# A change to a kernel

A Trainium2 kernel in Tile for eight cores. Each change is traced through the code before it is run; then its result is given, and at the end why.

## The inputs

From the reference program:

~~~python
D_MODEL = 1024
BATCH = 1
SEQ = 2048
DEPTH = 1
N_MEM = 256
HEAD_DIM = 64
SB_HEADS = 6
DSA_HEADS = 6
MEM_HEADS = 4
SB_W = SB_HEADS * HEAD_DIM
DSA_W = DSA_HEADS * HEAD_DIM
MEM_W = MEM_HEADS * HEAD_DIM
MIX_W = SB_W + DSA_W + MEM_W
KV_RANK = 128
IDX_HEADS = 8
IDX_DIM = 32
TOPK_MAX = 256
N_BUCKETS = 32
MAX_DISTANCE = 128
BLOCK_Q = 128
RMS_EPS = 1e-6
IN_SPLITS = (SB_W, SB_W, SB_W, SB_W,
             DSA_W, KV_RANK, DSA_W, IDX_HEADS * IDX_DIM, IDX_DIM, IDX_HEADS,
             MEM_W, MEM_W)
IN_COLS = sum(IN_SPLITS)
kernel_name = "hymba_sb_dsa_mem_hybrid"
_drawn_inputs = setup_float32
def setup_float32(seed: int = 0) -> dict:
    key = jax.random.key(0)
    ks = jax.random.split(key, 12)
    f32 = jnp.float32
    x = jax.random.normal(ks[0], (BATCH, SEQ, D_MODEL), f32)
    mem = jax.random.normal(ks[1], (BATCH, N_MEM, D_MODEL), f32)
    pre_norm_g = 1.0 + 0.05 * jax.random.normal(ks[2], (DEPTH, D_MODEL), f32)
    post_norm_g = 1.0 + 0.05 * jax.random.normal(ks[3], (DEPTH, D_MODEL), f32)
    w_in = jax.random.normal(ks[4], (DEPTH, D_MODEL, IN_COLS), f32) * D_MODEL ** -0.5
    w_uk = jax.random.normal(ks[5], (DEPTH, KV_RANK, DSA_HEADS, HEAD_DIM), f32) * KV_RANK ** -0.5
    w_uv = jax.random.normal(ks[6], (DEPTH, KV_RANK, DSA_HEADS, HEAD_DIM), f32) * KV_RANK ** -0.5
    kv_norm_g = 1.0 + 0.05 * jax.random.normal(ks[7], (DEPTH, KV_RANK), f32)
    w_mem_kv = jax.random.normal(ks[8], (DEPTH, D_MODEL, 2 * MEM_W), f32) * D_MODEL ** -0.5
    w_out = jax.random.normal(ks[9], (DEPTH, MIX_W, D_MODEL), f32) * MIX_W ** -0.5
    rel_bias = 0.5 * jax.random.normal(ks[10], (N_BUCKETS, DSA_HEADS), f32)
    return {"x": x, "mem": mem, "pre_norm_g": pre_norm_g, "post_norm_g": post_norm_g,
            "w_in": w_in, "w_uk": w_uk, "w_uv": w_uv, "kv_norm_g": kv_norm_g,
            "w_mem_kv": w_mem_kv, "w_out": w_out, "rel_bias": rel_bias}
def setup_float32(seed=0):
    import zlib
    import numpy as np
    out = dict(_drawn_inputs(seed))
    spreads = {}
    factors = {'kv_norm_g': 4.053}
    for name, (base, spread) in spreads.items():
        noise = np.random.default_rng([zlib.crc32(name.encode()), seed]).standard_normal(out[name].shape)
        drawn = base * np.exp(spread * noise) if base else spread * noise
        out[name] = __import__('jax').numpy.asarray(drawn.astype(out[name].dtype))
    for name, factor in factors.items():
        out[name] = (out[name] * factor).astype(out[name].dtype)
    return out
def setup_inputs():
    return {k: jnp.asarray(v).astype(jnp.bfloat16) for k, v in setup_float32(0).items()}
~~~

## The kernel

This version passes the check below. Parts that the changes do not touch are left out, as marked.

~~~python
import contextlib
import math
import numpy as np
import ml_dtypes
import concourse.bass as bass
import concourse.tile as tile
from concourse import mybir
from concourse.alu_op_type import AluOpType as A
AF = mybir.ActivationFunctionType
F32 = mybir.dt.float32
BF = mybir.dt.bfloat16
FH = mybir.dt.float16
FR = mybir.dt.float32r
PSUM = bass.MemoryType.PSUM
DRAM = bass.MemoryType.DRAM
ET = mybir.EngineType
D = 1024
S = 2048
NQ = 256
HD = 64
EPS = 1e-6
TOPK = 256
N_COARSE = 7
N_FINE = 10
C_SBQ, C_SBK, C_SBV, C_SBG = 0, 384, 768, 1152
C_DQ, C_CKV, C_DG, C_IQ, C_IK, C_IW, C_MQ, C_MG = 1536, 1920, 2048, 2432, 2688, 2720, 2728, 2984
NCOL = 3240
def input_shard_spec():
    return {"w_mem_kv": (None, None, ("core_a", "core_b", "hbm"))}
def _bucket(n):
    n = np.maximum(n, 0)
    nf = np.maximum(n, 1).astype(np.float32)
    large = 16 + (np.log(nf / np.float32(16)) / np.float32(math.log(8.0)) * np.float32(16)).astype(np.int32)
    return np.where(n < 16, n, np.minimum(large, 31))
def _consts():
    bf = ml_dtypes.bfloat16
    p = np.arange(128)
    ident = np.eye(128, dtype=np.float32)
    tri = -(p[:, None] >= p[None, :]).astype(np.float32)
    sel = np.zeros((128, 16), np.float32)
    sel[p, p % 16] = 1.0
    hl = ((p % 32) >= 16).astype(np.float32)[:, None]
# ... lines 43 to 65 left out
def kernel(tc, ins, outs):
# ... lines 67 to 76 left out
    for j in range(16):
        noff.append(noff[-1] + nn[j])
    NT = noff[16]
    pid = nc.sync.partition_id()
    evs = [0]
    def evac(out_, in_, scale=None):
        evs[0] += 1
        if evs[0] % 2:
            if scale is None:
                return nc.vector.tensor_copy(out_, in_)
            else:
                return nc.vector.tensor_scalar(out_, in_, scale, None, A.mult)
        else:
            return nc.scalar.activation(out_, in_, AF.Copy, scale=1.0 if scale is None else scale)
    def held(on, f, *args, **kw):
        one = f(*args, **kw)
        for o in on if isinstance(on, list) else [on]:
            tc.add_manual_dep(one.ins, o.ins.name, mybir.DependencyInfo(
                mybir.DependencyClass.Sync, mybir.DependencyReason.DATA), reason="held")
        return one
    stack = contextlib.ExitStack()
    with stack:
        per = stack.enter_context(tc.tile_pool(name="per", bufs=1))
        tmp = stack.enter_context(tc.tile_pool(name="tmp", bufs=2))
        rl = stack.enter_context(tc.tile_pool(name="rl", bufs=6))
        ov = stack.enter_context(tc.tile_pool(name="ov", bufs=1))
        ps = stack.enter_context(tc.tile_pool(name="ps", bufs=1, space=PSUM))
        def bank(shape, dt, nm, b):
            return ps.tile(shape, dt, name=nm, offset=2048 * b)
        MSG = 768 + 256 + 256 + 256 + 128
        com = per.tile([128, 336], BF, name="com")
        core = per.tile([128, 1056], BF, name="core")
        Qa = per.tile([128, 6, 256], BF, name="Qa")
        msgall = per.tile([128, 8, MSG], BF, name="msgall")
        qlat = per.tile([128, 6, 256], BF, name="qlat")
        mqT = per.tile([128, 2, 256], BF, name="mqT")
        gate = per.tile([128, 8, 256], BF, name="gate")
        mix = per.tile([128, 8, 256], BF, name="mix")
        iq4 = per.tile([128, 4, 8, 16], FR, name="iq4")
        identh = per.tile([128, 128], FH, name="identh")
        Wall = per.tile([128, 16, 32], FH, name="Wall")
        Dt = per.tile([128, 6, 32], BF, name="Dt")
        ones = per.tile([128, 64], BF, name="ones")
        zer = per.tile([128, 512], BF, name="zer")
        wuv = per.tile([128, 6, 64], BF, name="wuv")
        rstd = per.tile([128, 4], F32, name="rstd")
        mhalf = per.tile([128, 1], F32, name="mhalf")
        kvg = per.tile([128, 2], F32, name="kvg")
        hl = per.tile([128, 1], F32, name="hl")
        preg = per.tile([128, 8], BF, name="preg")
        pregf = per.tile([128, 8], F32, name="pregf")
        kvgb = per.tile([128, 1], BF, name="kvgb")
        rb = per.tile([32, 6], BF, name="rb")
        rb31 = per.tile([32, 6], BF, name="rb31")
        rbd = per.tile([32, 6], BF, name="rbd")
        ss = per.tile([128, 4], F32, name="ss")
        css = per.tile([128, 2], F32, name="css")
        am = per.tile([128, 8], F32, name="am")
        ident, tri, selc = com[:, 0:128], com[:, 128:256], com[:, 256:272]
        Mq, sbm, sb01 = core[:, 0:1024], core[:, 1024:1040], core[:, 1040:1056]
        ejb = com[:, 288:336]
        o_ = [0]
        def place(nbytes):
            a = o_[0]
            o_[0] += (nbytes + 31) // 32 * 32
            return a
        O_WQ = place(32768)
        O_WK = place(14336)
        O_WI = place(4736)
        O_XKT = place(4096)
        O_XQ = place(4096)
        O_MEM = place(4096)
        O_MT = place(4096)
        O_WM = place(2048)
        O_MSG = place(3328)
        O_KT = place(1536)
        O_IK = place(1024)
        place(256)
        O_XQT = place(4096)
        O_WU = place(4096)
        O_KE = place(12288)
        O_KO = place(12288)
        O_IKA = place(8192)
        O_S = place(12288)
        O_SB = place(6144)
        O_J = place(6144)
        def ovt(shape, dt, nm, off):
            return ov.tile(shape, dt, name=nm, offset=off)
        wq = ovt([128, 8, 2048], BF, "wq", O_WQ)
        wk = ovt([128, 8, 896], BF, "wk", O_WK)
        wi_ = ovt([128, 8, 296], BF, "wi_", O_WI)
        xkT = ovt([128, 8, 256], FH, "xkT", O_XKT)
        xq = ovt([128, 2, 1024], BF, "xq", O_XQ)
        xqT = ovt([128, 8, 256], FH, "xqT", O_XQT)
# ... lines 171 to 173 left out
        msg = ovt([128, MSG], BF, "msg", O_MSG)
# ... lines 175 to 179 left out
        KE = ovt([128, 3, 2048], BF, "KE", O_KE)
        KO = ovt([128, 3, 2048], BF, "KO", O_KO)
        ikall = ovt([128, 8, 256], FR, "ikall", O_IKA)
        xk = ovt([128, 2, 1024], BF, "xk", O_S)
        jks = [ovt([128, 1024], BF, f"jk{i}", O_J + 2048 + 2048 * i) for i in range(2)]
# ... lines 185 to 210 left out
        nc.vector.memset(Wall[:].rearrange("p g m -> p (g m)").bitcast(F32), 0.0)
        nc.vector.memset(Qa[:].rearrange("p h q -> p (h q)").bitcast(F32), 0.0)
        nc.vector.tensor_copy(hl[:], com[:, 272:273])
        nc.vector.tensor_copy(pregf[:], preg[:])
        lastn = [None, None]
        def normT(src, i0, xt):
            for a in range(2):
                jk = jks[a]
                nc.scalar.activation(jk[:], src[:, a, :], AF.Square, accum_out=ss[:, i0 + a:i0 + a + 1])
                ms = tmp.tile([128, 1], F32, tag="ms", name="ms")
                nc.vector.tensor_scalar(ms[:], ss[:, i0 + a:i0 + a + 1], 1.0 / D, EPS, A.mult, A.add)
                lastn[0] = nc.gpsimd.tensor_tensor(rstd[:, i0 + a:i0 + a + 1], ms[:], mhalf[:, 0:1], A.pow)
                xn = xns[a]
                nc.vector.tensor_scalar(xn[:], src[:, a, :], rstd[:, i0 + a:i0 + a + 1], None, A.mult)
                pt = bank([128, 8, 128], FH, "pt", 2 + a)
                for k in range(8):
                    nc.tensor.transpose(pt[:, k, :], xn[:, k * 128:(k + 1) * 128], identh[:])
                lastn[1] = nc.vector.tensor_tensor(
                    xt[:, :, a * 128:(a + 1) * 128], pt[:],
                    pregf[:].unsqueeze(2).broadcast_to([128, 8, 128]), A.mult)
        pai = [0]
        def pa(early=0):
            pai[0] += 1
            b = (pai[0] % 2, (0, 1, 4, 5, 6, 7)[pai[0] % 6], 2)[early]
            return bank([128, 512], F32, f"pa{pai[0]}", b)
        def projT(xt, lhs, outp):
            for k in range(8):
                nc.tensor.matmul(outp, lhs(k), xt[:, k, :], start=(k == 0), stop=(k == 7))
        normT(xk, 0, xkT)
        nc.gpsimd.tensor_copy(wxk[:].rearrange("p k (c d) -> p k c d", c=4),
                              wi_[:, :, 256:288].unsqueeze(2).broadcast_to([128, 8, 4, 32]))
        pk = pa(True)
        projT(xkT, lambda k: wxk[:, k, :], pk[:, 0:256])
        e_ik = evac(ik[:], pk[:, 0:256])
        held(e_ik, nc.sync.dma_start, wq[:, :, 0:384], wi[:, :, C_SBQ:C_SBK])
        held(e_ik, nc.sync.dma_start, core[:], core_d[bass.ds(pid, 1), :, :].rearrange("a p c -> p (a c)"))
        normT(xq, 2, xqT)
        nc.gpsimd.tensor_copy(wxw[:].rearrange("p k (h q) -> p k h q", q=16),
                              wi_[:, :, 288:296].unsqueeze(3).broadcast_to([128, 8, 8, 16]))
        with tc.issue_after(lastn[0].ins):
            for T_, t, r in ((KE, 0, 96), (KE, 2, 96), (KE, 1, 64), (KO, 0, 32), (KO, 2, 32), (KO, 1, 0)):
                nc.gpsimd.memset(T_[r:r + 32, t, :].bitcast(F32), 0.0)
        with tc.issue_after(lastn[1].ins):
            for T_, t, r in ((KE, 1, 96), (KE, 2, 64), (KO, 0, 0), (KO, 1, 32), (KO, 2, 0)):
                nc.vector.tensor_copy(T_[r:r + 32, t, :], KE[64:96, 0, :])
        for i in range(2):
            pk = pa(True)
            projT(xqT, lambda k: wi_[:, k, 128 * i:128 * i + 128], pk[:, 0:256])
            pv4 = pk[:, 0:256].rearrange("p (g r q) -> p g r q", r=4, q=16)
            for hh in range(4):
# ... lines 261 to 267 left out
        pk = pa(True)
# ... lines 269 to 271 left out
        pk = pa(True)
# ... lines 273 to 280 left out
        for t in range(3):
            pk = pa(True)
            projT(xkT, lambda k: wk[:, k, 128 * t:128 * t + 128], pk[:, 0:256])
            e_kt = evac(kT[:, t, :], pk[:, 0:256])
        held(e_kt, nc.sync.dma_start, wq[:, :, 768:1152], wi[:, :, C_DQ:C_CKV])
        held(e_kt, nc.sync.dma_start, wuk[:], ins["w_uk"][0].rearrange("r h d -> r (h d)"))
        held(e_kt, nc.sync.dma_start, wuvr[:], ins["w_uv"][0].rearrange("r h d -> r (h d)"))
        held(e_kt, nc.sync.dma_start, kvgb[:], ins["kv_norm_g"][0].rearrange("(p o) -> p o", o=1),
                          allow_slow_non_contiguous=True)
        held(e_kt, nc.sync.dma_start, wq[:, :, 1536:2048], wi[:, :, C_MQ:NCOL])
        held(e_kt, nc.sync.dma_start, wq[:, :, 384:768], wi[:, :, C_SBG:C_DQ])
        held(e_kt, nc.sync.dma_start, wq[:, :, 1152:1536], wi[:, :, C_DG:C_IQ])
        with tc.collective(replica_groups=groups,
                           shared_outs=[ikall[:], KE[0:64, :, :], KO[64:128, :, :], msgall[:]], sems=4) as cc:
# ... lines 295 to 300 left out
            cc.wait_inc(s0, n0, acquire=[ikall[:]])
            cc.wait_inc(s1, n1, acquire=[KE[0:64, :, :]])
            cc.wait_inc(s2, n2, acquire=[KO[64:128, :, :]])
            mV = msg[:, 0:768].rearrange("p (a c) -> p a c", a=2)
            mC = msg[:, 768:1024].rearrange("p (a c) -> p a c", a=2)
            mCT = msg[:, 1024:1280]
            mMT = msg[:, 1280:1536]
            for a in range(2):
                pk = pa(True)
                for k in range(8):
                    nc.tensor.matmul(pk[:], xkT[:, k, a * 128:(a + 1) * 128], wk[:, k, 384:896],
                                     start=(k == 0), stop=(k == 7))
                evac(mV[:, a, :], pk[:, 0:384])
                jk = jks[a]
                nc.scalar.activation(jk[:, 0:128], pk[:, 384:512], AF.Square, accum_out=css[:, a:a + 1])
                ms = tmp.tile([128, 1], F32, tag="ms", name="ms")
                nc.vector.tensor_scalar(ms[:], css[:, a:a + 1], 1.0 / 128, EPS, A.mult, A.add)
                rs = tmp.tile([128, 1], F32, tag="rs", name="rs")
                nc.gpsimd.tensor_tensor(rs[:], ms[:], mhalf[:, 0:1], A.pow)
                nc.vector.tensor_scalar(mC[:, a, :], pk[:, 384:512], rs[:], None, A.mult)
            pt = bank([128, 8, 128], BF, "ptc", 2)
            for a in range(2):
                nc.tensor.transpose(pt[:, a, :], mC[:, a, :], ident)
            nc.vector.tensor_copy(mCT, pt[:, 0:2, :].rearrange("p a c -> p (a c)"))
            for t in range(3):
                pk = pa(2)
                projT(xqT, lambda k: wq[:, k, 128 * t:128 * t + 128], pk[:, 0:256])
                nc.vector.tensor_scalar(Qa[0:64, 2 * t, :], pk[0:64, 0:256], 0.125, None, A.mult)
                nc.scalar.activation(Qa[64:128, 2 * t + 1, :], pk[64:128, 0:256], AF.Copy, scale=0.125)
            s_t = [ovt([128, 1024], F32, "s0", O_S), ovt([128, 2048], F32, "s1", O_S + 4096)]
            sb_t = [ovt([128, 1024], BF, "sb0", O_SB), ovt([128, 2048], BF, "sb1", O_SB + 2048)]
            pdi = [0]
            def scores(qt, kc, ci):
                sps = bank([128, 512], F32, f"sps{ci}", (3, 0)[ci % 2])
                full = 128 * (8 * qt + 1) >= 512 * (kc + 1)
                if not full:
                    nc.tensor.matmul(sps[:], zer[:, 0:128], zer[:, 0:512], start=True, stop=False,
                                     skip_group_check=True)
                for gb in range(2):
                    rts = []
                    for r in range(4):
                        g = qt * 8 + gb * 4 + r
                        lim = min(512, 128 * (g + 1) - 512 * kc)
                        if lim <= 0:
                            continue
                        pdi[0] += 1
                        pd = bank([128, 512], F32, f"pd{pdi[0]}", (4, 5, 6, 7, 1)[pdi[0] % 5])
                        rhs = ikall[32 * r:32 * r + 32, 2 * kc:2 * kc + 2, :].rearrange("p a k -> p (a k)")
                        nc.tensor.matmul(pd[:, 0:lim], iq4[32 * r:32 * r + 32, g // 4, :, :].rearrange("p h q -> p (h q)"),
                                         rhs[:, 0:lim], start=True, stop=True, tile_position=(32 * r, 0))
                        rt = rl.tile([128, 512], FH, tag="rt", name="rt")
                        if pdi[0] % 5 in (0, 2):
                            ev = nc.vector.tensor_scalar(rt[:, 0:lim], pd[:, 0:lim], 0.0, None, A.max)
                        else:
                            ev = nc.scalar.activation(rt[:, 0:lim], pd[:, 0:lim], AF.Relu)
                        rts.append((g, r, lim, rt, ev))
                    for g, r, lim, rt, ev in rts:
                        held([x[4] for x in rts], nc.tensor.matmul, sps[32 * r:32 * r + 32, 0:lim], Wall[:, g, :], rt[:, 0:lim],
                                         start=(full and gb == 0), stop=False, skip_group_check=True,
                                         tile_position=(0, 32 * r))
                nc.vector.tensor_reduce(am[:, ci:ci + 1], sps[:], mybir.AxisListType.X, A.max,
                                        apply_absolute_value=True)
                dst = s_t[qt][:, kc * 512:kc * 512 + 512]
                kk = kc - 2 * qt
                if kk >= 0:
                    nc.vector.tensor_tensor(dst, sps[:], Mq[:, kk * 512:kk * 512 + 512], A.add)
                else:
                    nc.scalar.activation(dst, sps[:], AF.Copy)
                nc.scalar.activation(sb_t[qt][:, kc * 512:kc * 512 + 512], dst, AF.Copy)
            for ci, (qt, kc) in enumerate(((0, 0), (0, 1), (1, 0), (1, 1), (1, 2), (1, 3))):
                scores(qt, kc, ci)
            for a in range(2):
                pt = bank([128, 8, 128], BF, f"ptm{a}", 2)
                for k in range(8):
                    nc.tensor.transpose(pt[:, k, :], memx[:, a, k * 128:(k + 1) * 128], ident)
                nc.scalar.activation(mT[:, :, a * 128:(a + 1) * 128], pt[:], AF.Copy)
            nc.gpsimd.tensor_copy(wm[:, :, 1, :], wm[:, :, 0, :])
            pk = pa(True)
            projT(mT, lambda k: wm[:, k, :, :].rearrange("p a c -> p (a c)"), pk[:, 0:256])
            evac(mMT, pk[:, 0:256])
            pk = pa(True)
            for a in range(2):
                for k in range(8):
                    nc.tensor.matmul(pk[:, a * 64:a * 64 + 64], mT[:, k, a * 128:(a + 1) * 128], wm[:, k, 0, :],
                                     start=(k == 0), stop=(k == 7))
            e_msg = evac(msg[:, 1536:1664], pk[:, 0:128])
            n3 = cc.remote_dma_broadcast_einops(msgall[:], msg[:], remote_sem=s3, repeat="R p k -> S p R k")
            cc.wait_inc(s3, n3, acquire=[msgall[:]])
        def KQ(h):
            return (KE if h % 2 == 0 else KO), h // 2, 64 * (h % 2)
        def Vk(j, c0, c1):
            return msgall[:, j // 2, (j % 2) * 384 + c0:(j % 2) * 384 + c1]
        SP = ovt([128, 6, NT], BF, "SP", O_WK)
        for j in range(16):
            n, o = nn[j], noff[j]
            for e in range(2):
                pz = bank([128, 3, 256], F32, f"pza{e}", 4 + 2 * e)
                for t in range(3):
                    h = 2 * t + e
                    K, tt, r = KQ(h)
                    nc.tensor.matmul(pz[:, t, 0:n], K[:, tt, j * 128:(j + 1) * 128], Qa[:, h, 16 * j:256],
                                     start=True, stop=True, skip_group_check=True)
                spv = SP[:].rearrange("p (t e) n -> p t e n", e=2)[:, :, e, o:o + n]
                last_sp = nc.scalar.activation(spv, pz[:, :, 0:n], AF.Softplus)
            nc.gpsimd.tensor_tensor(SP[:, :, o:o + 16], SP[:, :, o:o + 16],
                                    sb01.unsqueeze(1).broadcast_to([128, 6, 16]), A.mult)
        tc_after = tc.issue_after(last_sp.ins)
        nc.vector.tensor_copy(kvg[:, 0:1], kvgb[:])
        nc.vector.tensor_scalar(kvg[:, 1:2], kvg[:, 0:1], 0.125, None, A.mult)
        nc.vector.tensor_scalar(wuv[:].rearrange("p h d -> p (h d)"), wuvr[:], kvg[:, 0:1], None, A.mult)
        pt = bank([128, 8, 128], BF, "ptu", 2)
        for t in range(3):
            nc.tensor.transpose(pt[:, t, :], wuk[:, t * 128:(t + 1) * 128], ident)
        nc.vector.tensor_copy(wukT[:], pt[:, 0:3, :])
        for t in range(3):
            pk = pa(2)
            projT(xqT, lambda k: wq[:, k, 768 + 128 * t:768 + 128 * t + 128], pk[:, 0:256])
            dq = tmp.tile([128, 256], BF, tag="dq", name="dq")
            evac(dq[:], pk[:, 0:256])
            for e in range(2):
                pq = pa(2)
                nc.tensor.matmul(pq[:, 0:256], wukT[64 * e:64 * e + 64, t, :], dq[64 * e:64 * e + 64, :],
                                 start=True, stop=True)
                nc.vector.tensor_scalar(qlat[:, 2 * t + e, :], pq[:, 0:256], kvg[:, 1:2], None, A.mult)
        for t in range(2):
            pk = pa(2)
            projT(xqT, lambda k: wq[:, k, 1536 + 128 * t:1536 + 128 * t + 128], pk[:, 0:256])
            evac(mqT[:, t, :], pk[:, 0:256], scale=0.125)
        with tc_after:
            pc = bank([128, 2, 256], F32, "pc", 3)
            pos = {0: (2, 0), 2: (3, 0), 1: (0, 0), 3: (1, 0), 4: (2, 1), 5: (0, 1)}
            started = set()
            for j in range(16):
                n, o = nn[j], noff[j]
                for h in range(6):
                    c, s = pos[h]
                    held(last_sp, nc.tensor.matmul, pc[32 * c:32 * c + 32, s, 16 * j:256],
                         ejb[:, 16 - j:48 - j], SP[:, h, o:o + n],
                         start=(c not in started), stop=False, skip_group_check=True,
                         tile_position=(0, 32 * c))
                    started.add(c)
            for h in range(6):
                c, s = pos[h]
                sl = slice(32 * c, 32 * c + 32)
                th = tmp.tile([128, 256], BF, tag="th", name="th")
                nc.vector.tensor_copy(th[sl, :], pc[sl, s, :])
                t2 = tmp.tile([128, 256], BF, tag="t2", name="t2")
                nc.vector.tensor_scalar(t2[sl, :], th[sl, :], hl[sl, :], None, A.mult)
                nc.vector.tensor_tensor(Qa[sl, h, :], pc[sl, s, :], t2[sl, :], A.subtract)
            sm = per.tile([128, 64], F32, name="sm")
            sc = iter(range(64))
            def col():
                i = next(sc)
                return sm[:, i:i + 1]
            L = [1024, 2048]
            junk = [ovt([128, 1024], BF, "junk0", O_J), ovt([128, 2048], BF, "junk1", O_J + 2048)]
            sh_t = [ovt([128, 1024], FH, "sh0", O_SB), ovt([128, 2048], FH, "sh1", O_SB + 2048)]
            W, mid, cnt, stp, hw, rhw, nb, midf = [[col() for _ in range(2)] for _ in range(8)]
            for q in range(2):
                a0, a1 = (0, 2) if q == 0 else (2, 6)
                nc.vector.tensor_reduce(W[q], am[:, a0:a1], mybir.AxisListType.X, A.max)
                nc.vector.tensor_scalar(W[q], W[q], 1.0001, 1e-20, A.mult, A.add)
                nc.vector.memset(mid[q], 0.0)
                nc.vector.memset(midf[q], 1.02)
            def step(q, src, m, width, last):
                nc.vector.tensor_scalar(junk[q][:], src, m, 0.0, A.is_ge, A.add, accum_out=cnt[q])
                nc.vector.tensor_scalar(stp[q], cnt[q], float(TOPK), 1.0 if last else 0.5, A.is_ge, A.subtract)
                nc.vector.scalar_tensor_tensor(m, stp[q], width, m, A.mult, A.add)
            wid = per.tile([128, 2, N_COARSE], F32, name="wid")
            for q in range(2):
                for i in range(N_COARSE):
                    nc.vector.tensor_scalar(wid[:, q, i:i + 1], W[q], 0.5 ** i, None, A.mult)
                nc.vector.tensor_scalar(hw[q], W[q], 0.5 ** N_COARSE + 0.5 ** 8.9, None, A.mult)
                nc.vector.reciprocal(rhw[q], hw[q])
# ... lines 475 to 484 left out
            for t in (6, 7, 0, 1, 2, 3, 4, 5):
# ... lines 486 to 488 left out
                tg = tmp.tile([128, 256], F32, tag="tg", name="tg")
# ... lines 490 to 492 left out
            for m in range(2):
                pl = bank([128, 4, 256], F32, "plm", 0)
                for h in range(4):
                    r = 64 * (h % 2)
                    nc.tensor.matmul(pl[:, 2 * (h % 2) + h // 2, :],
                                     msgall[r:r + 64, h, 1280 + m * 128:1280 + m * 128 + 128],
                                     mqT[r:r + 64, h // 2, :], start=True, stop=True, skip_group_check=True)
                nc.scalar.activation(pm_[:, m, :, :], pl[:], AF.Exp)
            po2 = bank([128, 2, 256], F32, "po2", 2)
            ls2 = bank([128, 2, 256], F32, "ls2", 3)
            sto = set()
            for m in range(2):
                for h in range(4):
                    e = h % 2
                    vv = msgall[:, 4 + h, 1536 + m * 64:1536 + m * 64 + 64]
                    nc.tensor.matmul(po2[64 * e:64 * e + 64, h // 2, :], vv, pm_[:, m, 2 * (h % 2) + h // 2, :],
                                     start=(e not in sto), stop=False, skip_group_check=True)
                    nc.tensor.matmul(ls2[64 * e:64 * e + 64, h // 2, :], ones[:], pm_[:, m, 2 * (h % 2) + h // 2, :],
                                     start=(e not in sto), stop=False, skip_group_check=True)
                    sto.add(e)
            rl2 = ovt([128, 2, 256], F32, "rl2", O_IKA + 4096)
            nc.vector.reciprocal(rl2[:], ls2[:])
            nc.vector.scalar_tensor_tensor(rl2[:], rl2[:], 0.5, gate[:, 6:8, :], A.mult, A.mult)
            nc.vector.tensor_tensor(mix[:, 6:8, :], po2[:], rl2[:], A.mult)
            po = bank([128, 3, 256], F32, "po", 0)
            stp_ = set()
            for j in range(16):
                n, o = nn[j], noff[j]
                for e in range(2):
                    pz = bank([128, 3, 256], F32, f"pzb{e}", 4 + 2 * e)
                    for t in range(3):
                        h = 2 * t + e
                        K, tt, r = KQ(h)
                        nc.tensor.matmul(pz[:, t, 0:n], K[:, tt, j * 128:(j + 1) * 128], Qa[:, h, 16 * j:256],
                                         start=(t != 1), stop=False, skip_group_check=True)
                    for t in range(3):
                        h = 2 * t + e
                        nc.tensor.matmul(pz[:, t, 0:n], tri, SP[:, h, o:o + n], start=False, stop=True,
                                         skip_group_check=True)
                    spv = SP[:].rearrange("p (t e) n -> p t e n", e=2)[:, :, e, o:o + n]
                    last_b = nc.scalar.activation(spv, pz[:, :, 0:n], AF.Exp)
                nc.vector.tensor_tensor(SP[:, :, o:o + 16], SP[:, :, o:o + 16],
                                        sbm.unsqueeze(1).broadcast_to([128, 6, 16]), A.min)
            for j in range(16):
                n, o = nn[j], noff[j]
                for t in range(3):
                    for e in range(2):
                        h = 2 * t + e
                        key = (t // 2, e)
                        held(last_b, nc.tensor.matmul, po[64 * e:64 * e + 64, t, 16 * j:256],
                                         Vk(j, 64 * h, 64 * h + 64), SP[:, h, o:o + n], start=(key not in stp_), stop=False,
                                         skip_group_check=True)
                        stp_.add(key)
            for t in range(3):
                nc.vector.scalar_tensor_tensor(mix[:, t, :], po[:, t, :], 0.5, gate[:, t, :], A.mult, A.mult)
            PP = ovt([128, 6, NT], BF, "PP", O_WQ)
            for j in range(16):
                n, o = nn[j], noff[j]
                nbw = min(32, n)
                cT = msgall[:, j // 2, 1024 + (j % 2) * 128:1024 + (j % 2) * 128 + 128]
                for u in range(2):
                    pl = bank([128, 3, 256], F32, f"pl{u}", 4 + 2 * u)
                    for i in range(3):
                        nc.tensor.matmul(pl[:, i, 0:n], cT, qlat[:, 3 * u + i, 16 * j:256],
                                         start=(i != 1), stop=False, skip_group_check=True)
                    nc.tensor.matmul(pl[:, 0:2, 0:nbw], ident, Dt[:, 3 * u:3 * u + 2, 0:nbw],
                                     start=False, stop=True, skip_group_check=True)
                    nc.tensor.matmul(pl[:, 2, 0:nbw], ident, Dt[:, 3 * u + 2, 0:nbw],
                                     start=False, stop=True, skip_group_check=True)
                    nc.scalar.activation(PP[:, 3 * u:3 * u + 3, o:o + n], pl[:, :, 0:n], AF.Exp)
            wo = ovt([128, 8, 1024], BF, "wo", O_MEM)
            nc.sync.dma_start(wo[:], ins["w_out"][0].rearrange("(k p) c -> p k c", p=128))
            postg = ovt([128, 1024], BF, "postg", O_WQ + 26112)
            nc.sync.dma_start(postg[:], ins["post_norm_g"][0:1, :].partition_broadcast(128))
            xq2 = ovt([128, 2, 1024], BF, "xq2", O_WQ + 28160)
            nc.sync.dma_start(xq2[:], xs[:, bass.ds(pid, 1), :].rearrange("(a p) e d -> p a (e d)", p=128))
            maskT = ovt([128, 16, 256], BF, "maskT", O_XQT)
            yb = ovt([128, 2, 1024], BF, "yb", O_SB)
            yall = ovt([128, 2, 8, 1024], BF, "yall", O_KE)
            ppv = PP[:]
            for q in range(2):
                nc.vector.tensor_scalar(junk[q][:], sh_t[q][:], midf[q], None, A.is_ge)
                for b in range(q + 1):
                    pm = bank([128, 8, 128], BF, "pm", 2 + b)
                    for jj in range(8):
                        j = b * 8 + jj
                        nc.tensor.transpose(pm[:, jj, :], junk[q][:, j * 128:(j + 1) * 128], ident)
                    for e in range(2):
                        evac(maskT[:, b * 8:b * 8 + 8, q * 128 + 64 * e:q * 128 + 64 * e + 64]
                             .rearrange("p j (r c) -> p j r c", c=16),
                             pm[:].rearrange("p j (r e c) -> p j r e c", e=2, c=16)[:, :, :, e, :])
            for q in range(2):
# ... lines 585 to 629 left out
                s1 = tmp.tile([128, 1], F32, tag="ms", name="s1")
                nc.scalar.activation(jk[:], py[:], AF.Square, accum_out=s1[:])
                s1b = tmp.tile([128, 1], F32, tag="s1b", name="s1b")
                nc.vector.tensor_scalar(s1b[:], s1[:], 1.0 / D, EPS, A.mult, A.add)
                s2 = tmp.tile([128, 1], F32, tag="rs", name="s2")
# ... lines 635 to 646 left out
~~~

## The check

Each version is built for the chip and then run in the instruction-level simulator with its race detector on. The run must end, and the outputs must be finite and agree with the reference within bounds. A version can fail by a data race, a semaphore race, a deadlock, NaN or inf, wrong values, a read of memory that it has not written, or a refusal by the build. The simulator fills memory that was never written with NaN and refuses most reads of bytes that still belong to an earlier tile. Tile gives a tile its slot at its first write; tiles of one tag take their slots in the order in which the code first writes them, while other ready work may be reordered; a deadlock over slots is found when the kernel is built.

## Change 1, to the kernel above

~~~diff
--- before.py
+++ after.py
@@ -98,7 +98,7 @@
     with stack:
         per = stack.enter_context(tc.tile_pool(name="per", bufs=1))
         tmp = stack.enter_context(tc.tile_pool(name="tmp", bufs=2))
-        rl = stack.enter_context(tc.tile_pool(name="rl", bufs=6))
+        rl = stack.enter_context(tc.tile_pool(name="rl", bufs=8))
         ov = stack.enter_context(tc.tile_pool(name="ov", bufs=1))
         ps = stack.enter_context(tc.tile_pool(name="ps", bufs=1, space=PSUM))
         def bank(shape, dt, nm, b):
@@ -231,8 +231,11 @@
         pai = [0]
         def pa(early=0):
             pai[0] += 1
-            b = (pai[0] % 2, (0, 1, 4, 5, 6, 7)[pai[0] % 6], 2)[early]
+            b = (pai[0] % 3, (0, 1, 4, 5, 6, 7)[pai[0] % 6])[early]
             return bank([128, 512], F32, f"pa{pai[0]}", b)
+        def nb3():
+            pai[0] += 1
+            return pai[0] % 3
         def projT(xt, lhs, outp):
             for k in range(8):
                 nc.tensor.matmul(outp, lhs(k), xt[:, k, :], start=(k == 0), stop=(k == 7))
@@ -301,37 +304,11 @@
             cc.wait_inc(s0, n0, acquire=[ikall[:]])
             cc.wait_inc(s1, n1, acquire=[KE[0:64, :, :]])
             cc.wait_inc(s2, n2, acquire=[KO[64:128, :, :]])
-            mV = msg[:, 0:768].rearrange("p (a c) -> p a c", a=2)
-            mC = msg[:, 768:1024].rearrange("p (a c) -> p a c", a=2)
-            mCT = msg[:, 1024:1280]
-            mMT = msg[:, 1280:1536]
-            for a in range(2):
-                pk = pa(True)
-                for k in range(8):
-                    nc.tensor.matmul(pk[:], xkT[:, k, a * 128:(a + 1) * 128], wk[:, k, 384:896],
-                                     start=(k == 0), stop=(k == 7))
-                evac(mV[:, a, :], pk[:, 0:384])
-                jk = jks[a]
-                nc.scalar.activation(jk[:, 0:128], pk[:, 384:512], AF.Square, accum_out=css[:, a:a + 1])
-                ms = tmp.tile([128, 1], F32, tag="ms", name="ms")
-                nc.vector.tensor_scalar(ms[:], css[:, a:a + 1], 1.0 / 128, EPS, A.mult, A.add)
-                rs = tmp.tile([128, 1], F32, tag="rs", name="rs")
-                nc.gpsimd.tensor_tensor(rs[:], ms[:], mhalf[:, 0:1], A.pow)
-                nc.vector.tensor_scalar(mC[:, a, :], pk[:, 384:512], rs[:], None, A.mult)
-            pt = bank([128, 8, 128], BF, "ptc", 2)
-            for a in range(2):
-                nc.tensor.transpose(pt[:, a, :], mC[:, a, :], ident)
-            nc.vector.tensor_copy(mCT, pt[:, 0:2, :].rearrange("p a c -> p (a c)"))
-            for t in range(3):
-                pk = pa(2)
-                projT(xqT, lambda k: wq[:, k, 128 * t:128 * t + 128], pk[:, 0:256])
-                nc.vector.tensor_scalar(Qa[0:64, 2 * t, :], pk[0:64, 0:256], 0.125, None, A.mult)
-                nc.scalar.activation(Qa[64:128, 2 * t + 1, :], pk[64:128, 0:256], AF.Copy, scale=0.125)
             s_t = [ovt([128, 1024], F32, "s0", O_S), ovt([128, 2048], F32, "s1", O_S + 4096)]
             sb_t = [ovt([128, 1024], BF, "sb0", O_SB), ovt([128, 2048], BF, "sb1", O_SB + 2048)]
             pdi = [0]
             def scores(qt, kc, ci):
-                sps = bank([128, 512], F32, f"sps{ci}", (3, 0)[ci % 2])
+                sps = bank([128, 512], F32, f"sps{ci}", 3)
                 full = 128 * (8 * qt + 1) >= 512 * (kc + 1)
                 if not full:
                     nc.tensor.matmul(sps[:], zer[:, 0:128], zer[:, 0:512], start=True, stop=False,
@@ -344,7 +321,7 @@
                         if lim <= 0:
                             continue
                         pdi[0] += 1
-                        pd = bank([128, 512], F32, f"pd{pdi[0]}", (4, 5, 6, 7, 1)[pdi[0] % 5])
+                        pd = bank([128, 512], F32, f"pd{pdi[0]}", 4 + pdi[0] % 4)
                         rhs = ikall[32 * r:32 * r + 32, 2 * kc:2 * kc + 2, :].rearrange("p a k -> p (a k)")
                         nc.tensor.matmul(pd[:, 0:lim], iq4[32 * r:32 * r + 32, g // 4, :, :].rearrange("p h q -> p (h q)"),
                                          rhs[:, 0:lim], start=True, stop=True, tile_position=(32 * r, 0))
@@ -369,16 +346,42 @@
                 nc.scalar.activation(sb_t[qt][:, kc * 512:kc * 512 + 512], dst, AF.Copy)
             for ci, (qt, kc) in enumerate(((0, 0), (0, 1), (1, 0), (1, 1), (1, 2), (1, 3))):
                 scores(qt, kc, ci)
+            mV = msg[:, 0:768].rearrange("p (a c) -> p a c", a=2)
+            mC = msg[:, 768:1024].rearrange("p (a c) -> p a c", a=2)
+            mCT = msg[:, 1024:1280]
+            mMT = msg[:, 1280:1536]
             for a in range(2):
-                pt = bank([128, 8, 128], BF, f"ptm{a}", 2)
+                pk = pa()
+                for k in range(8):
+                    nc.tensor.matmul(pk[:], xkT[:, k, a * 128:(a + 1) * 128], wk[:, k, 384:896],
+                                     start=(k == 0), stop=(k == 7))
+                evac(mV[:, a, :], pk[:, 0:384])
+                jk = jks[a]
+                nc.scalar.activation(jk[:, 0:128], pk[:, 384:512], AF.Square, accum_out=css[:, a:a + 1])
+                ms = tmp.tile([128, 1], F32, tag="ms", name="ms")
+                nc.vector.tensor_scalar(ms[:], css[:, a:a + 1], 1.0 / 128, EPS, A.mult, A.add)
+                rs = tmp.tile([128, 1], F32, tag="rs", name="rs")
+                nc.gpsimd.tensor_tensor(rs[:], ms[:], mhalf[:, 0:1], A.pow)
+                nc.vector.tensor_scalar(mC[:, a, :], pk[:, 384:512], rs[:], None, A.mult)
+            pt = bank([128, 8, 128], BF, "ptc", nb3())
+            for a in range(2):
+                nc.tensor.transpose(pt[:, a, :], mC[:, a, :], ident)
+            nc.vector.tensor_copy(mCT, pt[:, 0:2, :].rearrange("p a c -> p (a c)"))
+            for t in range(3):
+                pk = pa()
+                projT(xqT, lambda k: wq[:, k, 128 * t:128 * t + 128], pk[:, 0:256])
+                nc.vector.tensor_scalar(Qa[0:64, 2 * t, :], pk[0:64, 0:256], 0.125, None, A.mult)
+                nc.scalar.activation(Qa[64:128, 2 * t + 1, :], pk[64:128, 0:256], AF.Copy, scale=0.125)
+            for a in range(2):
+                pt = bank([128, 8, 128], BF, f"ptm{a}", nb3())
                 for k in range(8):
                     nc.tensor.transpose(pt[:, k, :], memx[:, a, k * 128:(k + 1) * 128], ident)
                 nc.scalar.activation(mT[:, :, a * 128:(a + 1) * 128], pt[:], AF.Copy)
             nc.gpsimd.tensor_copy(wm[:, :, 1, :], wm[:, :, 0, :])
-            pk = pa(True)
+            pk = pa()
             projT(mT, lambda k: wm[:, k, :, :].rearrange("p a c -> p (a c)"), pk[:, 0:256])
             evac(mMT, pk[:, 0:256])
-            pk = pa(True)
+            pk = pa()
             for a in range(2):
                 for k in range(8):
                     nc.tensor.matmul(pk[:, a * 64:a * 64 + 64], mT[:, k, a * 128:(a + 1) * 128], wm[:, k, 0, :],
@@ -391,39 +394,42 @@
         def Vk(j, c0, c1):
             return msgall[:, j // 2, (j % 2) * 384 + c0:(j % 2) * 384 + c1]
         SP = ovt([128, 6, NT], BF, "SP", O_WK)
+        last_sp = []
         for j in range(16):
             n, o = nn[j], noff[j]
-            for e in range(2):
-                pz = bank([128, 3, 256], F32, f"pza{e}", 4 + 2 * e)
-                for t in range(3):
+            for t in range(3):
+                u = 3 * j + t
+                pz = bank([128, 2, 256], F32, f"pza{u}", 4 + u % 4)
+                for e in range(2):
                     h = 2 * t + e
                     K, tt, r = KQ(h)
-                    nc.tensor.matmul(pz[:, t, 0:n], K[:, tt, j * 128:(j + 1) * 128], Qa[:, h, 16 * j:256],
-                                     start=True, stop=True, skip_group_check=True)
-                spv = SP[:].rearrange("p (t e) n -> p t e n", e=2)[:, :, e, o:o + n]
-                last_sp = nc.scalar.activation(spv, pz[:, :, 0:n], AF.Softplus)
+                    nc.tensor.matmul(pz[:, e, 0:n], K[:, tt, j * 128:(j + 1) * 128], Qa[:, h, 16 * j:256],
+                                     start=(e == 0), stop=(e == 1), skip_group_check=True)
+                last_sp.append(nc.scalar.activation(SP[:, 2 * t:2 * t + 2, o:o + n], pz[:, :, 0:n], AF.Softplus))
             nc.gpsimd.tensor_tensor(SP[:, :, o:o + 16], SP[:, :, o:o + 16],
                                     sb01.unsqueeze(1).broadcast_to([128, 6, 16]), A.mult)
-        tc_after = tc.issue_after(last_sp.ins)
+        tc_after = contextlib.ExitStack()
+        for one in last_sp[-4:]:
+            tc_after.enter_context(tc.issue_after(one.ins))
         nc.vector.tensor_copy(kvg[:, 0:1], kvgb[:])
         nc.vector.tensor_scalar(kvg[:, 1:2], kvg[:, 0:1], 0.125, None, A.mult)
         nc.vector.tensor_scalar(wuv[:].rearrange("p h d -> p (h d)"), wuvr[:], kvg[:, 0:1], None, A.mult)
-        pt = bank([128, 8, 128], BF, "ptu", 2)
+        pt = bank([128, 8, 128], BF, "ptu", nb3())
         for t in range(3):
             nc.tensor.transpose(pt[:, t, :], wuk[:, t * 128:(t + 1) * 128], ident)
         nc.vector.tensor_copy(wukT[:], pt[:, 0:3, :])
         for t in range(3):
-            pk = pa(2)
+            pk = pa()
             projT(xqT, lambda k: wq[:, k, 768 + 128 * t:768 + 128 * t + 128], pk[:, 0:256])
             dq = tmp.tile([128, 256], BF, tag="dq", name="dq")
             evac(dq[:], pk[:, 0:256])
             for e in range(2):
-                pq = pa(2)
+                pq = pa()
                 nc.tensor.matmul(pq[:, 0:256], wukT[64 * e:64 * e + 64, t, :], dq[64 * e:64 * e + 64, :],
                                  start=True, stop=True)
                 nc.vector.tensor_scalar(qlat[:, 2 * t + e, :], pq[:, 0:256], kvg[:, 1:2], None, A.mult)
         for t in range(2):
-            pk = pa(2)
+            pk = pa()
             projT(xqT, lambda k: wq[:, k, 1536 + 128 * t:1536 + 128 * t + 128], pk[:, 0:256])
             evac(mqT[:, t, :], pk[:, 0:256], scale=0.125)
         with tc_after:
@@ -434,19 +440,21 @@
                 n, o = nn[j], noff[j]
                 for h in range(6):
                     c, s = pos[h]
-                    held(last_sp, nc.tensor.matmul, pc[32 * c:32 * c + 32, s, 16 * j:256],
+                    held(last_sp[-4:], nc.tensor.matmul, pc[32 * c:32 * c + 32, s, 16 * j:256],
                          ejb[:, 16 - j:48 - j], SP[:, h, o:o + n],
                          start=(c not in started), stop=False, skip_group_check=True,
                          tile_position=(0, 32 * c))
                     started.add(c)
+            ths = []
+            for s in range(2):
+                m = 128 if s == 0 else 96
+                th = tmp.tile([128, 256], BF, tag="th", name="th")
+                nc.scalar.activation(th[0:m, :], pc[0:m, s, :], AF.Copy, scale=hl[0:m, :])
+                ths.append(th)
             for h in range(6):
                 c, s = pos[h]
                 sl = slice(32 * c, 32 * c + 32)
-                th = tmp.tile([128, 256], BF, tag="th", name="th")
-                nc.vector.tensor_copy(th[sl, :], pc[sl, s, :])
-                t2 = tmp.tile([128, 256], BF, tag="t2", name="t2")
-                nc.vector.tensor_scalar(t2[sl, :], th[sl, :], hl[sl, :], None, A.mult)
-                nc.vector.tensor_tensor(Qa[sl, h, :], pc[sl, s, :], t2[sl, :], A.subtract)
+                nc.vector.tensor_tensor(Qa[sl, h, :], pc[sl, s, :], ths[s][sl, :], A.subtract)
             sm = per.tile([128, 64], F32, name="sm")
             sc = iter(range(64))
             def col():
@@ -518,19 +526,17 @@
             stp_ = set()
             for j in range(16):
                 n, o = nn[j], noff[j]
-                for e in range(2):
-                    pz = bank([128, 3, 256], F32, f"pzb{e}", 4 + 2 * e)
-                    for t in range(3):
+                for t in range(3):
+                    u = 3 * j + t
+                    pz = bank([128, 2, 256], F32, f"pzb{u}", 4 + u % 4)
+                    for e in range(2):
                         h = 2 * t + e
                         K, tt, r = KQ(h)
-                        nc.tensor.matmul(pz[:, t, 0:n], K[:, tt, j * 128:(j + 1) * 128], Qa[:, h, 16 * j:256],
-                                         start=(t != 1), stop=False, skip_group_check=True)
-                    for t in range(3):
-                        h = 2 * t + e
-                        nc.tensor.matmul(pz[:, t, 0:n], tri, SP[:, h, o:o + n], start=False, stop=True,
-                                         skip_group_check=True)
-                    spv = SP[:].rearrange("p (t e) n -> p t e n", e=2)[:, :, e, o:o + n]
-                    last_b = nc.scalar.activation(spv, pz[:, :, 0:n], AF.Exp)
+                        nc.tensor.matmul(pz[:, e, 0:n], K[:, tt, j * 128:(j + 1) * 128], Qa[:, h, 16 * j:256],
+                                         start=(e == 0), stop=False, skip_group_check=True)
+                    nc.tensor.matmul(pz[:, :, 0:n], tri, SP[:, 2 * t:2 * t + 2, o:o + n], start=False, stop=True,
+                                     skip_group_check=True)
+                    last_b = nc.scalar.activation(SP[:, 2 * t:2 * t + 2, o:o + n], pz[:, :, 0:n], AF.Exp)
                 nc.vector.tensor_tensor(SP[:, :, o:o + 16], SP[:, :, o:o + 16],
                                         sbm.unsqueeze(1).broadcast_to([128, 6, 16]), A.min)
             for j in range(16):
@@ -550,16 +556,14 @@
                 n, o = nn[j], noff[j]
                 nbw = min(32, n)
                 cT = msgall[:, j // 2, 1024 + (j % 2) * 128:1024 + (j % 2) * 128 + 128]
-                for u in range(2):
-                    pl = bank([128, 3, 256], F32, f"pl{u}", 4 + 2 * u)
-                    for i in range(3):
-                        nc.tensor.matmul(pl[:, i, 0:n], cT, qlat[:, 3 * u + i, 16 * j:256],
-                                         start=(i != 1), stop=False, skip_group_check=True)
-                    nc.tensor.matmul(pl[:, 0:2, 0:nbw], ident, Dt[:, 3 * u:3 * u + 2, 0:nbw],
+                for i in range(3):
+                    u = 3 * j + i
+                    pl = bank([128, 2, 256], F32, f"pl{u}", 4 + u % 4)
+                    nc.tensor.matmul(pl[:, :, 0:n], cT, qlat[:, 2 * i:2 * i + 2, 16 * j:256],
+                                     start=True, stop=False, skip_group_check=True)
+                    nc.tensor.matmul(pl[:, :, 0:nbw], ident, Dt[:, 2 * i:2 * i + 2, 0:nbw],
                                      start=False, stop=True, skip_group_check=True)
-                    nc.tensor.matmul(pl[:, 2, 0:nbw], ident, Dt[:, 3 * u + 2, 0:nbw],
-                                     start=False, stop=True, skip_group_check=True)
-                    nc.scalar.activation(PP[:, 3 * u:3 * u + 3, o:o + n], pl[:, :, 0:n], AF.Exp)
+                    nc.scalar.activation(PP[:, 2 * i:2 * i + 2, o:o + n], pl[:, :, 0:n], AF.Exp)
             wo = ovt([128, 8, 1024], BF, "wo", O_MEM)
             nc.sync.dma_start(wo[:], ins["w_out"][0].rearrange("(k p) c -> p k c", p=128))
             postg = ovt([128, 1024], BF, "postg", O_WQ + 26112)
~~~

### Trace

1. The hunks, in order.
- `rl` goes from 6 to 8 buffers of tag `rt`.
- `pa` gets a two-entry bank choice (banks 0 to 2 when not early). `nb3()` is new and shares the counter.
- The block writing `mV`, `mC`, `mCT` and `Qa` moves from before `scores` to after it. `sps` always takes bank 3; `pd` takes banks 4 to 7.
- `ptm`, `ptc`, `ptu` and the late projections use banks 0 to 2.
- `pza` becomes 48 one-bank tiles; `last_sp` becomes a list; `tc_after` becomes an ExitStack.
- The `th`/`t2` split becomes two scalar activations over `pc[0:m, s, :]`.
- `pzb` and `pl` become one-bank tiles of two heads.

2. Space. `rt` is 512 fp16, or 1024 bytes, so the pool grows by 2048. Tag `t2` (two times 512 bytes) disappears, giving a net +1024. The `ov` sum of `place` calls is 141,952 bytes. The printed `per` tiles sum to about 51,100. With `rl` at 8192 and the printed `tmp` tags at about 4,500, the total is near 205,800, against the Trainium skill's roughly 208 KiB usable (212,992). That leaves more than 5 KiB; lines left out may add a little, and the growth is small.

3. `pa`. Does any call still index entry 2? `pa(2)` occurred for the `Qa`, `dq`, `pq` and `mqT` projections; all four become `pa()`. `pa(True)` picks entry 1, the unchanged early banks. The gate loop's call is left out. Names `pa{n}` stay unique because `nb3` only advances the counter.

4. Scores banks. The four `pd` of one `gb` take four consecutive values of `pdi % 4`, so the four row tiles (32r, 0) never share a bank: pdi=1..4 gives 5, 6, 7, 4. The next group reuses a bank only after the earlier tile's evacuation. `held([x[4] for x in rts], ...)` needs up to four `rt` alive at once; eight slots hold two groups. `sps0` to `sps5` share bank 3, so each next start waits for the reduce and the copy of the previous one. That costs time, and closes no cycle because those readers need nothing from the next `sps`.

5. Moved block. Could `scores` have overwritten its inputs? `xkT` (O_XKT), `wk` (O_WK), `wq` and `xqT` do not meet `s_t` (O_S, 12,288 bytes) or `sb_t` (O_SB, 6,144 bytes). `jks` lie at O_J+2048 and O_J+4096, past O_SB+6144. `SP`, over `wk` and `xkT`, is first written after the block in program order, and its slot waits for those readers. `msg` is still complete (columns 0 to 1663) before `remote_dma_broadcast_einops`, and `Qa` is written before `pza`. Tags `ms` and `rs` keep their order, since `scores` uses neither. Safe.

6. `pza` flags. The tile is [128, 2, 256] fp32, 2048 bytes: exactly one bank. For e=0, `start=True` clears the bank's bits and writes columns 0..n-1. For e=1, `start=False` lands on columns 256..256+n-1, whose bits are clear, so it overwrites. This matches the Trainium skill's PSUM page: without `first_mm`, a clear bit means overwrite. j=0: n=256, both halves; j=8: n=128; j=15: n=16. The read `pz[:, :, 0:n]` touches only written columns.

7. `pzb` and `pl`. The same two-column opening is used, then `tri` over `[:, :, 0:n]` adds 2n ≤ 512 columns onto set bits. In `pl`, one matmul of 2n columns opens with start and `Dt[:, 2*i:2*i+2, 0:nbw]` adds to columns already written. Heads 2i and 2i+1 agree among `qlat`, `Dt` and `PP`. The `SP` in-place rewrite follows `tri`'s read of the same slice, a tracked write-after-read. Right values.

8. `tc_after`. `enter_context` runs at once, so the ordering also covers the `kvg`, `ptu`, `dq` and `mqT` code, not only the `with` body. Does that form a cycle? The edges only put later Scalar instructions, such as some `evac`s, behind softplus instructions. The softplus inputs are `Qa`, `KE`, `KO` and banks 4 to 7, none of which needs banks 0 to 2 freed by those `evac`s. Program order satisfies every edge, so only overlap is lost.

9. The new split. Each quadrant's value was bf16(pc)·hl subtracted from pc; `hl` is 0 or 1 (`_consts`, partly left out, shows that line), so bf16(pc·hl) is the same number. A [P, 1] scale is an ordinary ACTIVATE operand on the ScalarE page. Two `th` tiles alive at once fit two slots. Arithmetic is sound.

10. Which bytes of `pc` does the wider read cover? `pos = {0: (2, 0), 2: (3, 0), 1: (0, 0), 3: (1, 0), 4: (2, 1), 5: (0, 1)}`. Slot 0 gets c = 0, 1, 2, 3, so `m = 128` for s=0 is fully written: j=0 covers columns 0 to 255. Slot 1 gets only c=2 (h=4, partitions 64 to 95) and c=0 (h=5, partitions 0 to 31). For s=1, `m = 128 if s == 0 else 96` reads `pc[0:96, 1, :]`, which includes partitions 32 to 63 of columns 256 to 511.

11. Does anything write partitions 32 to 63 of slot 1? The only c=1 matmul is h=3, with s=0. Its `start=(c not in started)` clears the bits over the whole bank on that quadrant. The PSUM page says only bits are cleared and unwritten bytes keep old data. Column-tile outputs of c=0 and c=2 name other quadrants. Nothing between `pc = bank([128, 2, 256], F32, "pc", 3)` and the activation fills it; these lines are all printed.

12. What lies there? Bank 3 last held `sps5`, a full [128, 512] tile. So those bytes still belong to an earlier tile under the check's rule. The old code read `pc[sl, s, :]` for the six written pairs only, so it never touched them. The later subtract uses only written `ths[s][sl, :]` rows, so the stale rows would not reach `Qa`, but the activation itself reads them. This occurs on every schedule.

13. Weighing. The buffers, moved block, accumulation flags and ordering edges hold. The one certain fault is the s=1 activation reading partitions 32 to 63 of slot 1 of `pc`, never written in that tile and left from `sps5`. The forecast is a refusal of that read.

Verdict before the run: it reads memory that it has not written, or goes out of bounds (chance of passing: 7 in 100).

### Result

The version read memory that it had not written, or went out of bounds.

~~~text
concourse.bass_interp.WorkerFailure: Worker process crashed during simulation: 1 (exit code 1), 2 (exit code 1), 3 (exit code 1), 4 (exit code 1), 5 (exit code 1), 6 (exit code 1), 7 (exit code 1), 8 (exit code 1)
Worker 1 raised RuntimeError: Attempt to read data for psum tensor pc_1056 (id: 129) accessed memory that's potentially conflicting with
- sps5_623 (line 105, id: 54)
(The other workers' errors are in this exception's `raised`, and on stderr.)
~~~

## Trying a fix

Steps 10 to 12 found this fault: `pc_1056` conflicts with `sps5_623` because `pc[0:m, s, :]` with m = 96 includes partitions 32 to 63, unwritten in slot 1. The read must cover only partitions 0 to 31 and 64 to 95; `Qa` row positions stay fixed.

~~~diff
--- before.py
+++ after.py
@@ -448,7 +448,7 @@
             ths = []
             for s in range(2):
-                m = 128 if s == 0 else 96
                 th = tmp.tile([128, 256], BF, tag="th", name="th")
-                nc.scalar.activation(th[0:m, :], pc[0:m, s, :], AF.Copy, scale=hl[0:m, :])
+                for r0, r1 in (((0, 128),), ((0, 32), (64, 96)))[s]:
+                    nc.scalar.activation(th[r0:r1, :], pc[r0:r1, s, :], AF.Copy, scale=hl[r0:r1, :])
                 ths.append(th)
             for h in range(6):
~~~

Each scalar read now covers only quadrants that the matmuls wrote: all four in slot 0, and c=0 and c=2 in slot 1. The later subtract uses exactly those rows of `ths`. The patch adds one activation and no tile, so space and the two `th` slots stay the same. The remaining risk is a second fault in the reordered banks or later phases that the crash hid; the printed bank widths and written columns agree, so passing is likely. Chance of passing: 90 in 100.

The patched version passed the check.

The run confirms that the patched version passes the whole check in the simulator; it was not run on a chip. The patch cures the fault: neither activation for slot 1 reads partitions 32 to 63 of that slot, which no matmul of `pc` writes. It gives up the single activation for slot 1, which becomes two, and adds no ordering. The other printed reads of `pc` need no such change. No run tested the change's other hunks alone, so none is proven by itself.

## Why change 1 failed

The deciding rule is the check's: the simulator refuses most reads of bytes that still belong to an earlier tile, this activation's among them, even if the result is discarded. Clearing the flag bits of a quadrant does not write its data, as the Trainium skill's PSUM page says. Before the change, `pc[sl, s, :]` took one written (quadrant, slot) pair at a time, which protected these lines.

Only the checker objects: the subtracts use `ths[s][sl, :]` for written pairs, so the stale rows of `th` reach nothing. On a chip this is not run.

The trace in hindsight. Steps 10 to 12 decided it, and they hold. Recounted: `place` total 141,952 bytes, 48 `pza` tiles, `pdi` 1 to 4 giving banks 5, 6, 7, 4. Step 3 left the gate loop's `pa` call open, and step 2 left room for unseen lines; the patched version builds and passes with both unchanged, which settles those doubts. The same pass supports the flags of steps 6 and 7 and the early `enter_context` of step 8, in the simulator only and as parts of the whole version.

To carry over. When per-block reads of a PSUM tile are merged into one wider partition range, list which (quadrant, column slot) pairs the matmuls write and check that the range holds no unwritten pair, even if its result is discarded.
